# A change to a kernel

A Trainium2 kernel in raw Bass. Each change is traced through the code before it is run; then its result is given, and at the end why.

## The inputs

From the reference program:

~~~python
D_MODEL = 1024
BATCH = 1
SEQ = 256
DEPTH = 2
N_MIXERS = 2
N_RWKV_LAYERS = (DEPTH + 1) // 2
N_GMLP_LAYERS = DEPTH // 2
N_MEM = 256
RWKV_HEAD = 64
RWKV_HEADS = D_MODEL // RWKV_HEAD
LORA_DECAY = 64
LORA_AAA = 64
LORA_GATE = 160
GN_EPS = 64e-5
GMLP_CHUNK = 128
GMLP_WIDTH = 2 * D_MODEL
GMLP_GROUP_DIM = 128
GMLP_GROUPS = GMLP_WIDTH // GMLP_GROUP_DIM
XATTN_HEADS = 4
XATTN_HEAD_DIM = D_MODEL // XATTN_HEADS
D_FF = 2816
RMS_EPS = 1e-6
N_A_LAYERS = DEPTH // 2
N_B_LAYERS = DEPTH - N_A_LAYERS
A_HEADS = 8
A_KEY_DIM = 128
A_VAL_DIM = D_MODEL // A_HEADS
A_FORGET_DIM = A_HEADS * A_KEY_DIM
A_VAL_WIDTH = A_HEADS * A_VAL_DIM
A_IN_WIDTH = 2 * A_FORGET_DIM + 2 * A_VAL_WIDTH
A_CHUNK = 64
B_WINDOWS = (128, 512, 2048)
B_DILATIONS = (1, 4, 16)
B_GROUPS = 3
B_HEADS = 16
B_HEAD_DIM = D_MODEL // B_HEADS
B_QKV_WIDTH = B_GROUPS * B_HEADS * B_HEAD_DIM
B_BLOCK = 128
NUM_BUCKETS = 32
MAX_DISTANCE = 2048
EPS = 1e-6
_drawn_inputs = setup_inputs
def setup_inputs(seed=0):
    out = dict(first_inputs(seed))
    for name, value in second_inputs(seed + 1).items():
        if name != "x":
            out[name + "_2"] = value
    return out
def setup_inputs(seed=0):
    import zlib
    import numpy as np
    out = dict(_drawn_inputs(seed))
    spreads = {}
    factors = {'mem_norm': 4.624,
     'xattn_norm': 7.285,
     'rwkv_w1': 3.633,
     'rwkv_w2': 3.595,
     'rwkv_k_k': 2.846,
     'rwkv_ln_b': 6.795,
     'gmlp_v_norm': 5.664,
     'k_gain_2': 4.108,
     'b_q_gain_2': 3.857}
    for name, (base, spread) in spreads.items():
        noise = np.random.default_rng([zlib.crc32(name.encode()), seed]).standard_normal(out[name].shape)
        drawn = base * np.exp(spread * noise) if base else spread * noise
        out[name] = __import__('jax').numpy.asarray(drawn.astype(out[name].dtype))
    for name, factor in factors.items():
        out[name] = (out[name] * factor).astype(out[name].dtype)
    return out
~~~

## The kernel

This version passes the check below. Parts that the changes do not touch are left out, as marked.

~~~python
from contextlib import ExitStack
import math
import numpy as np
import concourse.bass as bass
from concourse import mybir
F32 = mybir.dt.float32
F32R = mybir.dt.float32r
I32 = mybir.dt.int32
ALU = mybir.AluOpType
ACT = mybir.ActivationFunctionType
AX = mybir.AxisListType
P = 128
T = 256
D = 1024
NC = D // P
F = 2816
FC = F // P
RING = 4
# ... lines 19 to 24 left out
    def done(self, ins, label):
        ins.then_inc(self.sem, 1)
        self.n += 1
        self.counts[label] = self.n
    def wait(self, eng, label):
        eng.wait_ge(self.sem, self.counts.get(label, 1))
# ... lines 31 to 37 left out
    at, out = 0, {}
# ... lines 39 to 53 left out
HEAD = 64
GROUPS = 3
WINDOWS, DILATIONS = (128, 512, 2048), (1, 4, 16)
BUCKETS, MAX_DISTANCE = 32, 2048
REACH = 3 * P
# ... lines 59 to 71 left out
def column_masks():
    low = (np.arange(P) < CHUNK).astype(np.float32)
    cols = [low, 1 - low, -low, low - 1, np.full(P, EPS), np.full(P, 64e-5), np.ones(P),
            low * HEAD ** -0.5, (1 - low) * HEAD ** -0.5]
    cols += [np.full(P, j == 7) for j in range(15)]
    return np.stack(cols, 1).astype(np.float32)
LOW, HIGH, NEG_LOW, NEG_HIGH, C_EPS, C_GN_EPS, C_ONE, LOW_SCALED, HIGH_SCALED, ONE_HOT = range(10)
MASKS = ["identity", "ones", "head_ones", "strict", "incl", "causal"] + [f"pair{lv}" for lv in range(7)] + ["pair0_lower", "reset"]
def bias_constants():
# ... lines 81 to 85 left out
    table = np.zeros((BUCKETS + GROUPS, REACH), np.float32)
    table[bucket, np.arange(REACH)] = 1.0
    table[:BUCKETS, dist < 0] = 0.0
    for g in range(GROUPS):
        ok = (dist >= 0) & (dist <= WINDOWS[g]) & (dist % DILATIONS[g] == 0)
        table[BUCKETS + g] = np.where(ok, 0.0, NEG)
    pick = np.kron(np.eye(GROUPS), np.ones((1, 16))).astype(np.float32)
    return table, pick
def plan(blocks):
    st = []
    for b in blocks:
# ... lines 97 to 113 left out
        elif b == "dil":
            st.extend(Stage(f"dil_{x}{g}", NC, 1, 8) for x in "kqv" for g in range(GROUPS))
# ... lines 116 to 153 left out
class Resources:
    def __init__(self, nc, ctx, io, counts):
# ... lines 156 to 171 left out
        self.sel = sb("sel", [P, NC * 16])
# ... lines 173 to 190 left out
        self.bank = [ctx.enter_context(nc.psum_tensor(f"bank{b}", [P, 512], F32)) for b in range(8)]
# ... lines 192 to 196 left out
        self.banks_freed = sem("banks_freed")
# ... lines 198 to 214 left out
        self.pe_done = Steps(sem("mixer_products"), counts.setdefault("mixer_products", {}))
        self.act_done = Steps(sem("mixer_activations"), counts.setdefault("mixer_activations", {}))
        self.dve_done = Steps(sem("mixer_vectors"), counts.setdefault("mixer_vectors", {}))
        self.pool_done = Steps(sem("mixer_pool"), counts.setdefault("mixer_pool", {}))
        self.loads_before = 0
    def at(self, name, offset, shape, dt=F32):
# ... lines 221 to 228 left out
    def col(self, i):
        return self.cols[:, i:i + 1]
class Shared:
# ... lines 232 to 282 left out
    def pe_slab(self, pe, s, bank, moving, ready=None, chunks=range(NC), first=True, whole=True, spare=3):
        k, q = self.k, s % RING
        pe.wait_ge(k.lo_ready, s + 1)
        pe.wait_ge(k.banks_freed, RING + s + 1 - spare)
# ... lines 287 to 298 left out
    def keys_hi(self, act, c):
        k = self.k
        act.activation(k.Kh[:, c, :], k.X[:, c, :], ACT.Copy, scale=k.v1("kv_norm", c)).then_inc(k.kv_hi, 1)
# ... lines 302 to 314 left out
    def pe_stage(self, pe, st, moving, ready, between=None, after_first=None, late=False, rest=False, chunks_first=False, pair=False):
        k = self.k
        def first_pair(middle):
            for chunks in (range(st.width - 1), range(st.width - 1, st.width)):
                if chunks.start and middle:
                    middle()
                for q in range(2):
                    s, last = st.base + q, chunks.stop == st.width
                    if not last:
                        pe.wait_ge(k.lo_ready, s + 1)
                        pe.wait_ge(k.banks_freed, s + 1)
# ... lines 326 to 334 left out
        def body(i, skip=0):
            for q in range(skip, RING):
                s, kg = st.base + RING * i + q, q % st.per_tile
                pe.wait_ge(k.lo_ready, s + 1)
                if kg == 0:
                    pe.wait_ge(k.banks_freed, s + 1)
# ... lines 341 to 351 left out
        def by_chunks():
            for kc in range(st.width):
                ready(0, kc)
                for q in range(RING):
                    if kc == 0:
                        pe.wait_ge(k.lo_ready, st.base + q + 1)
                        pe.wait_ge(k.banks_freed, st.base + q + 1)
# ... lines 359 to 396 left out
    def dve_project(self, dve, st, dest, scaled=True, before=None, between=None):
# ... lines 398 to 400 left out
        def body(i, ahead):
            for q in range(RING):
# ... lines 403 to 410 left out
                ins.then_inc(k.banks_freed, 1)
                self.dve_lo(dve, s + RING, q, ahead)
        run(dve, st, body, between)
    def prep(self, eng, e, src, gain, c, split=True, square=True, wait=None):
        k = self.k
        ns, nq = self.split_n[e] + c, self.square_n[e] + c
        if e == "act":
            if wait:
                wait(c)
            if split:
                eng.activation(k.Hh[:, c, :], src[:, c, :], ACT.Copy, scale=k.v1(gain, c)).then_inc(k.h_hi, 1)
            if square:
                if nq >= 2:
                    eng.wait_ge(k.sq_added, nq - 1)
                eng.activation(k.SQ[:, c % 2, :], src[:, c, :], ACT.Square).then_inc(k.sq_ready, 1)
# ... lines 426 to 447 left out
    def act_resid(self, act, st, gain, keys=False):
        k, split = self.k, gain not in UNSPLIT
        for c in range(NC):
# ... lines 451 to 453 left out
            if gain:
                self.prep(act, "act", k.X, gain, c, split,
                          wait=lambda _: act.wait_ge(k.banks_freed, RING + s + st.per_tile))
# ... lines 457 to 464 left out
    def dve_resid(self, dve, st, coef, gain, keys=False):
        k, split = self.k, gain not in UNSPLIT
        late = st.per_tile == 1
        def prepare(c):
            dve.wait_ge(k.banks_freed, RING + st.base + (c + 1) * st.per_tile)
            self.prep(dve, "dve", k.X, gain, c, split)
        for c in range(NC):
            s = st.base + c * st.per_tile
            dve.wait_ge(k.slab_used, s + st.per_tile)
            dve.scalar_tensor_tensor(k.X[:, c, :], k.bank[s % RING][:, :T], coef, k.X[:, c, :],
                                     ALU.mult, ALU.add).then_inc(k.banks_freed, st.per_tile)
# ... lines 476 to 486 left out
    def norm(self, eng, e, then=None):
# ... lines 488 to 494 left out
        elif e == "act":
# ... lines 496 to 498 left out
            eng.activation(k.STD[:], k.bank[4][:, :T], ACT.Sqrt, bias=k.col(C_EPS), scale=1.0 / D).then_inc(k.std_ready, 1)
# ... lines 500 to 505 left out
    def norm_exp(self, eng, e):
        k, n = self.k, self.norm_n[e]
        if e == "act":
            eng.wait_ge(k.ss_ready, n + 1)
            eng.activation(k.STD[:], k.bank[4][:, :T], ACT.Ln, bias=k.col(C_EPS), scale=1.0 / D).then_inc(k.std_ready, 1)
            eng.wait_ge(k.std_ready, n + 1)
            eng.activation(k.R[:], k.STD[:], ACT.Exp, scale=-0.5).then_inc(k.rstd_ready, 1)
        self.norm_n[e] += 1
class FeedForward:
# ... lines 515 to 521 left out
        done = 2 + FC * self.n
# ... lines 523 to 545 left out
    def dve(self, dve):
# ... lines 547 to 552 left out
        def body(i, ahead):
            for j in range(2):
# ... lines 555 to 562 left out
                dve.tensor_tensor(k.up[:, j, :], k.bank[2 * j + 1][:, :T], k.R[:], ALU.mult).then_inc(k.banks_freed, 2)
                dve.wait_ge(k.silu_done, g + 3)
                dve.wait_ge(k.banks_freed, RING + s + 2)
# ... lines 566 to 575 left out
class Memory:
# ... lines 577 to 583 left out
        s, half = i // 2, i % 2
# ... lines 585 to 591 left out
    def pe_values(self, pe):
        k = self.k
        for b in range(4):
            pe.wait_ge(k.banks_freed, RING + self.st.base + NC + 2 * b + 2)
# ... lines 596 to 609 left out
    def dve_slab(self, dve, s):
        sh, k, st = self.sh, self.k, self.st
        at, q = st.base + s, s % RING
# ... lines 613 to 616 left out
        dve.tensor_tensor(out, k.bank[q][:, :T], k.R[:], ALU.mult).then_inc(k.banks_freed, 1)
# ... lines 618 to 625 left out
class CrossAttention:
    HEADS, DH = 4, 256
    def __init__(self, sh, name, nxt):
# ... lines 629 to 632 left out
        self.Q = k.at(n + "Q", a, [P, NC, T])
# ... lines 634 to 638 left out
    def pe(self, pe):
        sh, k, n = self.sh, self.k, self.name
        sh.pe_first_stage(pe, self.sq)
        def scores(h):
            pe.wait_ge(k.banks_freed, RING + self.sq.base + 2 * h + 2)
# ... lines 644 to 648 left out
            for half in range(2):
                for c in range(2):
                    ins = pe.matmul(k.bank[4 + h % 2][:, half * T:(half + 1) * T],
                                    self.Q[:, 2 * h + c, half * P:(half + 1) * P], k.memk[:, 2 * h + c, :],
# ... lines 653 to 682 left out
    def act(self, act):
# ... lines 684 to 686 left out
        def exponentials(h):
# ... lines 688 to 690 left out
            for half in range(2):
                ins = act.activation(self.E[:, h % 2, half, :], k.bank[4 + h % 2][:, half * T:(half + 1) * T], ACT.Exp,
                                     bias=self.st[:, h, 1, half:half + 1], scale=1.0 / 16,
# ... lines 694 to 707 left out
    def dve(self, dve):
        sh, k, n = self.sh, self.k, self.name
        sh.norm(dve, "dve")
        sh.dve_project(dve, self.sq, lambda i, q: self.Q[:, bass.ds(RING * i + q, 1), :].rearrange("p a t -> p (a t)"))
# ... lines 712 to 736 left out
class GatedMlp:
# ... lines 738 to 798 left out
    def act(self, act):
# ... lines 800 to 806 left out
        def gelu(s):
            act.wait_ge(k.banks_freed, RING + st.base + s + 1)
            act.activation(self.VU[:, s, :], self.TMP[:, s % RING, :], ACT.Gelu_apprx_tanh).then_inc(k.gelu_done, 1)
        def square(s):
# ... lines 811 to 813 left out
            k.act_done.done(act.activation(self.SQ[:, s % 2, :], self.V[:, s, :], ACT.Square), f"g.sq{s}")
        def deviation():
            act.preload_act_table(ACT.Sqrt)
            k.pe_done.wait(act, "g.ss")
            k.act_done.done(act.activation(k.STD[:], k.bank[4][:, :T], ACT.Sqrt, bias=k.col(C_EPS), scale=1.0 / (2 * D)), "g.std")
# ... lines 819 to 844 left out
    def dve(self, dve):
# ... lines 846 to 848 left out
        def slab(s):
            dve.wait_ge(k.slab_used, st.base + s + 1)
            dve.wait_ge(k.gelu_done, s + 1)
            dve.tensor_tensor(self.TMP[:, s % RING, :], k.bank[s % RING][:, :T], k.R[:], ALU.mult).then_inc(k.banks_freed, 1)
# ... lines 853 to 861 left out
        def scale(g):
# ... lines 863 to 889 left out
        for u in range(G):
# ... lines 891 to 895 left out
            if 0 <= u - 2 < 8:
                scale(2 * (u - 2))
                scale(2 * (u - 2) + 1)
# ... lines 899 to 924 left out
class Hgrn2:
    H = 8
    def __init__(self, sh, name, nxt):
# ... lines 928 to 931 left out
        self.Q, self.CUM, self.K, self.V, self.G = (big(n, a + 8 * KB * j) for j, n in enumerate(("Q", "CUM", "K", "V", "G")))
# ... lines 933 to 935 left out
        self.S = k.at("hS", 24 * KB, [P, 2 * self.H, P])
# ... lines 937 to 941 left out
    def pe(self, pe):
# ... lines 943 to 946 left out
        for b in range(4):
            pe.wait_ge(k.banks_freed, RING + sh.stage["hgrn_g"].base)
# ... lines 949 to 955 left out
        def gram(label, left, right, count):
            nonlocal n
            for b in range(count // 4):
# ... lines 959 to 963 left out
                else:
                    pe.wait_ge(k.banks_freed, RING + sh.stage["hgrn_g"].base + NC)
# ... lines 966 to 975 left out
        gram(n, lambda u: self.K[:, u // 2, (u % 2) * P:(u % 2 + 1) * P],
             lambda u: self.Q[:, u // 2, (u % 2) * P:(u % 2 + 1) * P], 2 * H)
# ... lines 978 to 1012 left out
    def act(self, act):
# ... lines 1014 to 1019 left out
        def project(x, dst=None):
            st = sh.stage[f"hgrn_{x}"]
            def silu(i, q):
                act.wait_ge(k.banks_freed, RING + st.base + RING * i + q + 1)
# ... lines 1024 to 1026 left out
        def decays(n):
# ... lines 1028 to 1031 left out
            d(act.activation(v[:, :, :b], v[:, :, :b], ACT.Exp, scale=-1.0), f"h.el{n}")
        project("q", self.Q)
        project("f")
        act.wait_ge(k.banks_freed, RING + sh.stage["hgrn_f"].base + NC)
        d(act.activation(self.LV[1][:], self.CUM[:], ACT.Sigmoid), "h.sig")
        d(act.activation(self.K[:], self.CUM[:], ACT.Sigmoid, scale=-1.0), "h.nsig")
        project("i")
        k.dve_done.wait(act, "h.f7")
        d(act.activation(self.LV[1][:], self.LV[1][:], ACT.Ln), "h.lnf")
# ... lines 1041 to 1052 left out
        d(act.activation(a[:, :, :P], a[:, :, :P], ACT.Exp, scale=-1.0), f"h.el{n}")
        for b in range(4):
# ... lines 1055 to 1058 left out
            d(act.activation(self.LV[0][:, sl, :], ps, ACT.Square), f"h.osq{b}")
        k.pe_done.wait(act, "h.oss")
        d(act.activation(self.S8[:], k.bank[0][:H, :T], ACT.Sqrt, bias=k.cols[:H, C_EPS:C_EPS + 1], scale=1.0 / P), "h.ostd")
# ... lines 1062 to 1066 left out
    def dve(self, dve):
        sh, k, H, C = self.sh, self.k, self.H, self.C
        def d(ins, label):
            k.dve_done.done(ins, label)
            k.dve_done.wait(dve, label)
# ... lines 1072 to 1094 left out
        def multiply(n, lv):
            b = 1 << lv
            a, q, kk = view(self.LV[n % 3], b), view(self.Q, b), view(self.K, b)
# ... lines 1098 to 1113 left out
        project("q", self.Q)
# ... lines 1115 to 1148 left out
        k.dve_done.done(dve.tensor_tensor(a[:, :, P:], a[:, :, P:], self.Q[:, :, P:], ALU.mult), f"h.lvr{n + 1}")
# ... lines 1150 to 1166 left out
                k.dve_done.done(dve.tensor_tensor(self.Y[:, sl, :], self.Y[:, sl, :], k.bank[b][:].rearrange("p (h t) -> p h t", h=2),
                                                  ALU.mult), f"h.o32{b}")
            if b:
                k.act_done.wait(dve, f"h.oh{b - 1}")
                sl = slice(2 * b - 2, 2 * b)
                k.dve_done.done(dve.tensor_tensor(self.Ol[:, sl, :], self.Y[:, sl, :], self.Oh[:, sl, :].bitcast(F32), ALU.subtract),
                                f"h.ol{b - 1}")
        sh.dve_resid(dve, sh.stage["hgrn_o"], 1.0, self.next_gain)
class Dilated:
    ORDER = tuple((x, g) for x in "kqv" for g in range(GROUPS))
    def __init__(self, sh, name, nxt):
        self.sh, self.k, self.next_gain = sh, sh.k, nxt
        k, a = sh.k, sh.k.A0
        nc = k.nc
        self.base = sh.stage["dil_k0"].base
        self.so = sh.stage["dil_o"]
        self.K = [k.at(f"dK{z}", a + 3 * z * KB, [P, GROUPS, T]) for z in range(2)]
        self.RK = k.at("dRK", a + 6 * KB, [P, GROUPS, T])
        self.KSQ = k.at("dKSQ", a + 9 * KB, [P, GROUPS, T])
        self.Q = [k.at(f"dQ{z}", a + (12 + 3 * z) * KB, [P, GROUPS, T]) for z in range(2)]
        self.QSQ = k.at("dQSQ", a + 18 * KB, [P, GROUPS, T])
        self.VF = k.at("dVF", a + 21 * KB, [P, GROUPS, T])
        self.VT = k.at("dVT", a + 24 * KB, [P, 2, GROUPS, P])
        self.S = k.at("dS", a + 27 * KB, [P, 2, 9, P])
        self.OS = [k.at(f"dOS{z}", a + (36 + 3 * z) * KB, [P, 2, P]) for z in range(2)]
        self.st = k.at("dst", a + 37 * KB, [P, 4, 2, 2])
        self.RQ = k.at("dRQ", a + 37 * KB + 64, [P, 2, 2, GROUPS, 2])
        self.GG = k.at("dGG", a + 37 * KB + 192, [P, GROUPS])
        self.RR = k.at("dRR", a + 38 * KB, [P, T])
        self.B = [k.at(f"dB{z}", (86 + 6 * z) * KB, [P, 2, GROUPS, T]) for z in range(2)]
        self.BT = k.at("dBT", 98 * KB, [BUCKETS + GROUPS, REACH])
        self.BL = k.at("dBL", 99 * KB + 512, [BUCKETS + GROUPS, 48])
        self.BR = k.at("dBR", 100 * KB, [48, REACH])
        self.PT = k.at("dPT", 102 * KB, [P, 2, 9, P])
        self.Oh = k.at("dOh", 32 * KB, [P, NC, T], F32R)
        self.Ol = k.at("dOl", 111 * KB, [P, NC, T], F32R)
        self.bias = nc.dram_tensor("dil_bias", (48, REACH), F32).ap()
        self.loads = 32 + k.loads_before
        k.loads_before += 32
    def slab(self, c, x, g):
        return self.base + 9 * c + self.ORDER.index((x, g))
    def bank(self, s):
        return self.k.bank[(s - self.base) % 3]
    def bank_o(self, u):
        return self.k.bank[3 if u < 2 * NC - 1 else 4]
    def sp(self, sp):
        sh, k = self.sh, self.k
        for c in range(NC):
            for x, g in self.ORDER:
                s = self.slab(c, x, g)
                sp.wait_ge(k.lo_ready, s - (RING - 1))
                sh.sp_slab(sp, s % RING, sh.stage[f"dil_{x}{g}"].row + c)
    def pe(self, pe):
        sh, k = self.sh, self.k
        n = sh.split_n["pe"]
        sh.split_n["pe"] += NC
        for c in range(NC):
            for i, (x, g) in enumerate(self.ORDER):
                s = self.slab(c, x, g)
                if x == "q":
                    sh.pe_slab(pe, s, self.bank(s), lambda kc: (k.Hh[:, kc, :], k.Hl[:, kc, :]),
                               (lambda kc: pe.wait_ge(k.h_lo, n + kc + 1)) if c == g == 0 else None)
                else:
                    sh.pe_slab(pe, s, self.bank(s), lambda kc: (k.Kh[:, kc, :], k.Kl[:, kc, :]),
                               (lambda kc: pe.wait_ge(k.kv_lo, kc + 1)) if c == i == 0 else None)
                if c == 0 and i == 0:
                    pe.wait_ge(k.mixer_loads, self.loads)
                    k.pe_done.done(pe.matmul(k.bank[7][:48, :REACH], self.BL[:], self.BT[:], start=True, stop=True), "d.bias")
                if c == 0 and i == 1:
                    sh.norm(pe, "pe")
                if c and i == 0:
                    self.pe_values(pe, c - 1)
                    self.pe_transposes(pe, 2 * c - 2)
                if c and i == 1:
                    self.pe_scores(pe, 2 * c - 1)
                if c and i == 2:
                    self.pe_output(pe, 2 * c - 2)
                if i == 3:
                    self.pe_key_sums(pe, c)
                if c and i == 4:
# ... lines 1247 to 1254 stand in the diff
        ready = lambda kc: k.dve_done.wait(pe, f"d.ol{kc}")
        s, last = self.so.base, NC - 1
        self.pe_values(pe, last)
        self.pe_transposes(pe, 2 * last)
        sh.pe_slab(pe, s, k.bank[0], moving, ready, chunks=range(last - 1), whole=False)
        self.pe_scores(pe, 2 * last + 1)
        sh.pe_slab(pe, s + 1, k.bank[1], moving, chunks=range(last - 1), whole=False)
        self.pe_output(pe, 2 * last)
        self.pe_heads(pe, last - 1)
        sh.pe_slab(pe, s + 2, k.bank[2], moving, chunks=range(last - 1), whole=False)
        k.dve_done.wait(pe, f"d.o{2 * last}")
        sh.pe_slab(pe, s + 3, k.bank[3], moving, chunks=range(last - 1), whole=False, spare=RING)
        self.pe_transposes(pe, 2 * last + 1)
        for m in range(4):
            sh.pe_slab(pe, s + m, k.bank[m], moving, ready, chunks=range(last - 1, last), first=False, whole=False, spare=RING)
        self.pe_output(pe, 2 * last + 1)
        self.pe_heads(pe, last)
        for m in range(4):
            sh.pe_slab(pe, s + m, k.bank[m], moving, ready, chunks=range(last, NC), first=False, spare=RING)
        for m in range(4, NC):
            sh.pe_slab(pe, s + m, k.bank[m % RING], moving, spare=RING)
    def pe_key_sums(self, pe, c):
        k = self.k
        k.act_done.wait(pe, f"d.ksq{c}")
        k.act_done.wait(pe, f"d.vt{c - 1}" if c else "d.bias")
        if c:
            k.dve_done.wait(pe, f"d.o{2 * c - 2}")
        if c >= 3:
            k.dve_done.wait(pe, f"d.ol{c - 3}")
        for g in range(GROUPS):
            out = k.bank[7][:, g * T:(g + 1) * T] if g < 2 else k.bank[3][:, :T]
            ins = pe.matmul(out, k.head_ones, self.KSQ[:, g, :], start=True, stop=True)
        k.pe_done.done(ins, f"d.ks{c}")
    def pe_values(self, pe, c):
        k = self.k
        k.dve_done.wait(pe, f"d.v{c}")
        k.act_done.wait(pe, f"d.rq{c}")
        if c:
            k.dve_done.wait(pe, f"d.o{2 * c - 1}")
        if c >= 2:
            k.dve_done.wait(pe, f"d.ol{c - 2}")
        for half in range(2):
            for g in range(GROUPS):
                j = GROUPS * half + g
# ... lines 1299 to 1305 stand in the diff
        if u:
            k.act_done.wait(pe, f"d.pt{u - 1}")
# ... lines 1308 to 1325 stand in the diff
    def pe_transposes(self, pe, u):
        k = self.k
        k.act_done.wait(pe, f"d.exp{u}")
        for j in range(9):
            ins = pe.transpose(k.bank[4 + j // 4][:, (j % 4) * P:(j % 4 + 1) * P], self.S[:, u % 2, j, :], k.ident)
        k.pe_done.done(ins, f"d.t{u}")
    def pe_output(self, pe, u):
# ... lines 1333 to 1340 stand in the diff
            n = GROUPS * (half + 1)
            for j in range(n):
                g, key_half = (j, 0) if half == 0 else (j // 2, j % 2)
                ins = pe.matmul(out, self.PT[:, e, 3 * half + j, :], self.VT[:, key_half, g, f], start=j == 0, stop=j == n - 1)
        k.pe_done.done(ins, f"d.o{u}")
    def pe_heads(self, pe, c):
        k = self.k
        k.dve_done.wait(pe, f"d.o{2 * c + 1}")
        k.act_done.wait(pe, f"d.rk{c + 2}" if c + 2 < NC else f"d.vt{NC - 1}")
        if c == NC - 1:
            k.dve_done.wait(pe, f"d.ol{c - 1}")
        for half in range(2):
            ins = pe.transpose(k.bank[7][:, half * P:(half + 1) * P], self.OS[c % 2][:, half, :], k.ident)
        k.pe_done.done(ins, f"d.ot{c}")
    def act(self, act):
        sh, k = self.sh, self.k
        d = lambda ins, label: k.act_done.done(ins, label)
        act.dma_start(self.BT[:], k.io["bias_table"]).then_inc(k.mixer_loads, 16)
        act.dma_start(self.BL[:], k.io["bias_rows"]).then_inc(k.mixer_loads, 16)
        for c in range(NC):
            for i, (x, g) in enumerate(self.ORDER):
                s = self.slab(c, x, g)
                sh.act_hi(act, s + RING, s % RING, 8, s // RING + 1)
                if c == 0 and i == 1:
                    k.pe_done.wait(act, "d.bias")
                    d(act.activation(self.BR[:], k.bank[7][:48, :REACH], ACT.Copy), "d.bias")
                    k.act_done.wait(act, "d.bias")
                    act.dma_start(self.bias, self.BR[:]).then_inc(k.mixer_stores, 16)
                    sh.norm(act, "act")
                    act.preload_act_table_set("natural_log_exp_and_others")
                    act.wait_ge(k.rstd_ready, sh.norm_n["act"])
                    d(act.activation(self.RR[:], k.R[:, ::-1], ACT.Copy), "d.rr")
                if c == 0 and i == 3:
                    act.wait_ge(k.mixer_stores, 16)
                    self.act_load(act, 0)
                if c and i == 0:
                    self.act_probabilities(act, 2 * c - 2)
                    self.act_values(act, c - 1)
                if i == 2:
                    k.dve_done.wait(act, f"d.kraw{c}")
                    d(act.activation(self.KSQ[:], self.K[c % 2][:], ACT.Square), f"d.ksq{c}")
                if c and i == 2:
                    self.act_exp(act, 2 * c - 1)
                if i == 3:
                    self.act_key_scales(act, c)
                if i == 3 and c + 1 < NC:
# ... lines 1387 to 1395 stand in the diff
                    self.act_query_scales(act, c)
                if i == 7:
                    self.act_exp(act, 2 * c)
        last = NC - 1
        self.act_probabilities(act, 2 * last)
        self.act_values(act, last)
        self.act_exp(act, 2 * last + 1)
        self.act_heads(act, last - 1)
        self.act_probabilities(act, 2 * last + 1)
        self.act_heads(act, last)
        sh.act_resid(act, self.so, self.next_gain)
    def act_load(self, act, c):
        k = self.k
        if c >= 2:
            k.dve_done.wait(act, f"d.add{2 * (c - 2) + 1}")
        for e in range(2):
            src = bass.AP(self.bias.tensor, (2 * c + e) * REACH, [[1, P], [16 * REACH, GROUPS], [1, T]])
            act.dma_start(self.B[c % 2][:, e], src).then_inc(k.pair_loaded[c % 2], 16)
    def act_key_scales(self, act, c):
        k = self.k
        k.pe_done.wait(act, f"d.ks{c}")
        eps = k.col(C_EPS)
        k.act_done.done(act.activation(self.RK[:, :2, :].rearrange("p g t -> p (g t)"), k.bank[7][:], ACT.Ln, bias=eps,
                                       scale=1.0 / HEAD), f"d.lk{c}")
        k.act_done.done(act.activation(self.RK[:, 2, :], k.bank[3][:, :T], ACT.Ln, bias=eps, scale=1.0 / HEAD), f"d.lk{c}")
        k.act_done.wait(act, f"d.lk{c}")
# ... lines 1422 to 1430 stand in the diff
        k = self.k
        k.pe_done.wait(act, f"d.vt{c}")
        flat = self.VT[:].rearrange("p h g f -> p (h g f)")
        k.act_done.done(act.activation(flat[:, :512], k.bank[7][:], ACT.Copy), f"d.vt{c}")
        k.act_done.done(act.activation(flat[:, 512:], k.bank[3][:, :T], ACT.Copy), f"d.vt{c}")
    def act_exp(self, act, u):
        k, e = self.k, u % 2
        k.dve_done.wait(act, f"d.nmax{u}")
        for half in range(2):
            s = self.S[:, e, 3 * half:3 + 6 * half, :]
            k.act_done.done(act.activation(s, s, ACT.Exp, bias=self.st[:, 1, e, half:half + 1],
                                           accum_out=self.st[:, 2, e, half:half + 1]), f"d.exp{u}")
    def act_probabilities(self, act, u):
        k = self.k
        k.pe_done.wait(act, f"d.t{u}")
        for b, n in ((0, 4), (1, 4), (2, 1)):
            k.act_done.done(act.activation(self.PT[:, u % 2, 4 * b:4 * b + n, :],
                                           k.bank[4 + b][:, :n * P].rearrange("p (a t) -> p a t", a=n), ACT.Copy), f"d.pt{u}")
    def turned(self):
        return self.k.bank[7][:, :T].rearrange("p (h t) -> p h t", h=2)[:, :, ::-1]
    def out(self, t, c):
        return t[:, c, :].rearrange("p (h t) -> p h t", h=2)
    def act_heads(self, act, c):
        k = self.k
        k.pe_done.wait(act, f"d.ot{c}")
        k.act_done.done(act.activation(self.out(self.Oh, c), self.turned(), ACT.Copy), f"d.oh{c}")
    def dve(self, dve):
        sh, k = self.sh, self.k
        d = lambda ins, label: k.dve_done.done(ins, label)
        kg, qg = (k.vec[:, COL[n]:COL[n] + GROUPS] for n in ("k_gain", "q_gain"))
        d(dve.scalar_tensor_tensor(self.GG[:], kg, HEAD ** -0.5, qg, ALU.mult, ALU.mult), "d.gg")
        for c in range(NC):
            z = c % 2
            for i, (x, g) in enumerate(self.ORDER):
                s = self.slab(c, x, g)
                if c == 0 and x == "q" and g == 0:
                    k.act_done.wait(dve, "d.rr")
                dve.wait_ge(k.slab_used, s + 1)
                bank = self.bank(s)[:, :T]
                if x == "k":
                    ins = dve.tensor_tensor(self.K[z][:, g, :], bank, k.RKV[:], ALU.mult)
                elif x == "q":
                    ins = dve.tensor_tensor(self.Q[z][:, g, :], bank[:, ::-1], self.RR[:], ALU.mult)
                else:
                    ins = dve.tensor_tensor(self.VF[:, g, :], bank, k.RKV[:], ALU.mult)
                ins.then_inc(k.banks_freed, 1)
                if g == GROUPS - 1:
                    dve.wait_ge(k.banks_freed, RING + s + 1)
                    d(dve.engine_nop(), {"k": f"d.kraw{c}", "q": f"d.qraw{c}", "v": f"d.v{c}"}[x])
                sh.dve_lo(dve, s + RING, s % RING, 8)
                if c == 0 and i == 1:
                    sh.norm(dve, "dve")
                if c and i == 1:
                    self.dve_bias(dve, 2 * c - 1)
                if c and i == 2:
                    self.dve_normalize(dve, 2 * c - 2)
                if i == 4:
                    self.dve_keys(dve, c)
                if i == 6:
                    self.dve_bias(dve, 2 * c)
                if c >= 2 and i == 6:
                    self.dve_heads(dve, c - 2)
                if c and i == 7:
                    self.dve_normalize(dve, 2 * c - 1)
        last = NC - 1
        self.dve_bias(dve, 2 * last + 1)
        self.dve_normalize(dve, 2 * last)
        self.dve_heads(dve, last - 1)
        self.dve_normalize(dve, 2 * last + 1)
        self.dve_heads(dve, last)
        sh.dve_resid(dve, self.so, 1.0, self.next_gain)
    def dve_keys(self, dve, c):
        k = self.k
        k.act_done.wait(dve, f"d.rk{c}")
        for g in range(GROUPS):
            x = self.K[c % 2][:, g, :]
            k.dve_done.done(dve.scalar_tensor_tensor(x, x, self.GG[:, g:g + 1], self.RK[:, g, :], ALU.mult, ALU.mult), f"d.k{c}")
    def dve_bias(self, dve, u):
        k, c, e = self.k, u // 2, u % 2
        dve.wait_ge(k.pair_loaded[c % 2], 32 * (c // 2 + 1))
        k.act_done.wait(dve, f"d.rq{c}")
        k.pe_done.wait(dve, f"d.s{u}")
        s, B, R = self.S[:, e], self.B[c % 2][:, e], self.RQ[:, c % 2]
        for g in range(GROUPS):
# ... lines 1515 to 1521 left out
        for half in range(2):
# ... lines 1523 to 1526 left out
    def dve_normalize(self, dve, u):
# ... lines 1528 to 1532 left out
        for half in range(2):
            k.dve_done.done(dve.tensor_scalar(self.OS[u // 2 % 2][:, half, e * HEAD:(e + 1) * HEAD],
                                              self.bank_o(u)[:, half * HEAD:(half + 1) * HEAD],
# ... lines 1536 to 1541 left out
class Rwkv7:
# ... lines 1543 to 1547 left out
    def __init__(self, sh, name, nxt):
# ... lines 1549 to 1586 left out
        self.AX = [k.at(f"rAX{z}", (s + 16 * z + 10) * KB, [P, 2, 4, HEAD]) for z in range(2)]
# ... lines 1588 to 1616 left out
        for x, bank, cols in (("g", 7, slice(0, 128)), ("h", 4, slice(128, 160))):
# ... lines 1618 to 1752 left out
    def pe_before(self, pe, c):
        k, z, AR = self.k, c % 2, self.ar(c)
        def l():
# ... lines 1756 to 1758 left out
            elif c:
                k.dve_done.wait(pe, "r.max2")
                k.dve_done.wait(pe, "r.g2b0")
                pe.wait_ge(k.banks_freed, RING + self.st["v"].base + 5)
# ... lines 1763 to 1777 left out
        def g1():
            if c == 0:
                pe.wait_ge(k.banks_freed, RING + self.st["v"].base)
            elif c == 1:
                pe.wait_ge(k.banks_freed, RING + self.st["v"].base + 6)
# ... lines 1783 to 1789 left out
        def t1():
            if c >= 2:
                k.dve_done.wait(pe, f"r.ys{c - 2}")
            elif c:
                k.act_done.wait(pe, "r.t10")
                pe.wait_ge(k.banks_freed, RING + self.st["v"].base + 8)
            else:
                pe.wait_ge(k.banks_freed, RING + self.st["v"].base + 1)
# ... lines 1798 to 1801 left out
        def t2():
            if c >= 2:
                k.dve_done.wait(pe, f"r.ht{c - 2}")
            elif c:
                k.act_done.wait(pe, "r.t20")
                pe.wait_ge(k.banks_freed, RING + self.st["v"].base + 7)
# ... lines 1808 to 1825 left out
    def pe_invert(self, pe, c):
# ... lines 1827 to 1829 left out
        for lv in range(1, self.LEVELS + 1):
# ... lines 1831 to 1837 left out
            def e(lv=lv, a=a):
                if lv == 1:
                    if c == 0:
                        pe.wait_ge(k.banks_freed, RING + self.st["v"].base + 3)
# ... lines 1842 to 1954 left out
    def act(self, act):
# ... lines 1956 to 1983 left out
        for n in range(12):
# ... lines 1985 to 1991 left out
            else:
                dst, b = (self.SIG, "w0") if kind == "w" else (self.A, "a0")
                for j in range(2):
                    c = 2 * pair + j
                    d(act.activation(dst[:, c, :], k.bank[4 + n % 4][:, j * T:(j + 1) * T], ACT.Sigmoid, bias=k.v1(b, c)), f"r.l2{n}")
        split("v", self.XV)
        act.preload_act_table_set("natural_log_exp_and_others")
        for s in range(NC):
            self.act_high(act, "k", s)
            if s == 1:
                act.wait_ge(k.banks_freed, RING + st["k"].base + 1)
# ... lines 2003 to 2018 left out
    def act_keys(self, act, p):
# ... lines 2020 to 2023 left out
        d(act.activation(self.SQ[:], self.K[:, p, :], ACT.Square, scale=k.v1("k_k", p)), f"r.sq{p}")
        d(act.activation(self.KN[:], self.K[:, p, :], ACT.Copy, scale=k.v1("k_k", p)), f"r.kn{p}")
        d(act.activation(self.TA[:], self.A[:, p, :], ACT.Identity, bias=self.OMA[:, p:p + 1], scale=k.v1("k_a", p)), f"r.ta{p}")
        d(act.activation(self.NA[:], self.A[:, p, :], ACT.Copy, scale=-1.0), f"r.na{p}")
# ... lines 2028 to 2030 left out
    def act_decays(self, act, p):
# ... lines 2032 to 2036 left out
        d(act.activation(self.PPX[:, :, 1:], self.CS[:].rearrange("p (j t) -> p j t", j=4), ACT.Exp, scale=-self.DECAY), f"r.p{p}")
        d(act.activation(self.PI[:], self.CS[:], ACT.Exp, scale=self.DECAY), f"r.pinv{p}")
    def act_key_norm(self, act, p):
# ... lines 2040 to 2042 left out
        d(act.activation(self.SS[:], self.SS[:], ACT.Ln), f"r.lnk{p}")
        k.act_done.wait(act, f"r.lnk{p}")
        d(act.activation(self.SS[:], self.SS[:], ACT.Exp, scale=-0.5), f"r.rn{p}")
        d(act.activation(self.PT[:, p, :], self.PPX[:, :, CHUNK], ACT.Copy), f"r.pt{p}")
    def act_round(self, act, n):
# ... lines 2048 to 2050 left out
        after, before, pre, post = 0 <= a < NC, 0 <= b < NC, p < NC, 0 <= o < NC
# ... lines 2052 to 2064 left out
        if post:
            k.dve_done.wait(act, f"r.yc{o}")
            d(act.activation(self.YSQ[:], self.YC[:], ACT.Square), f"r.ysq{o}")
# ... lines 2068 to 2082 left out
        if post:
            k.pe_done.wait(act, f"r.var{o}")
            d(act.activation(self.RS[:], k.bank[6][:, :T], ACT.Ln, bias=k.col(C_GN_EPS), scale=1.0 / HEAD), f"r.lny{o}")
            k.act_done.wait(act, f"r.lny{o}")
            d(act.activation(self.RS[:], self.RS[:], ACT.Exp, scale=-0.5), f"r.rs{o}")
# ... lines 2088 to 2108 left out
        if before:
            k.pe_done.wait(act, f"r.t2{b}")
            src = k.bank[6][:].rearrange("p (k h f) -> p h k f", k=2, h=2)
            d(act.activation(self.BKT[z][:, 0:2, :, :], src, ACT.Copy, scale=k.col(LOW)), f"r.t2{b}")
            d(act.activation(self.BKT[z][:, 2, :, :], src[:, 0, :, :], ACT.Copy, scale=k.col(HIGH)), f"r.t2{b}")
# ... lines 2114 to 2118 left out
        def d(ins, label):
            k.dve_done.done(ins, label)
# ... lines 2121 to 2223 left out
    def dve_slab(self, dve, x, s):
        k = self.k
        dve.wait_ge(k.slab_used, self.st[x].base + s + 1)
        bank, out = (s % RING, self.K) if x == "k" else (self.VALUE_BANKS[s], self.V)
        dve.tensor_copy(out[:, s, :], k.bank[bank][:, :T]).then_inc(k.banks_freed, 1)
# ... lines 2229 to 2246 left out
    def dve_finish(self, dve, o):
        k = self.k
        def yc():
# ... lines 2250 to 2253 left out
            k.dve_done.done(dve.scalar_tensor_tensor(self.YC[:].rearrange("p (h t) -> p h t", h=2), ps, -1.0 / HEAD, self.ar(o)[:, :, 0, :],
# ... lines 2255 to 2364 left out
        def d(ins, label):
            k.pool_done.done(ins, label)
            k.pool_done.wait(pool, label)
# ... lines 2368 to 2422 left out
def program(nc, io, blocks, counts):
    with ExitStack() as ctx:
# ... lines 2425 to 2434 left out
        def _(sp):
# ... lines 2436 to 2447 left out
            sp.wait_ge(k.banks_freed, RING + sh.n_slabs)
# ... lines 2449 to 2457 left out
        def _(act):
            for dst, src in ((k.vec, "vec"), (k.cols, "cols")):
                act.dma_start(dst[:], io[src]).then_inc(k.loaded, 16)
            for dst, src in ((k.masks, "masks"), (k.sel, "sel")):
# ... lines 2462 to 2477 left out
        def _(dve):
            dve.sem_inc(k.banks_freed, RING)
# ... lines 2480 to 2513 left out
def lay_out(a, blocks):
# ... lines 2515 to 2540 left out
    for g in range(GROUPS):
        w[f"dil_q{g}"] = a["b_w_q_2"][0][:, g * D:(g + 1) * D]
        w[f"dil_k{g}"] = a["w_kv_2"][:, g * D:(g + 1) * D]
        w[f"dil_v{g}"] = a["w_kv_2"][:, (GROUPS + g) * D:(GROUPS + g + 1) * D]
# ... lines 2545 to 2565 left out
def extra_layout(out, a):
# ... lines 2567 to 2577 left out
    feature = np.arange(D) // HEAD
    out["to_heads"] = (np.arange(16)[:, None] == feature[None]).reshape(16, NC, P).astype(np.float32)
    out["sel"] = (feature.reshape(NC, P, 1) == np.arange(16)).transpose(1, 0, 2).reshape(P, NC * 16).astype(np.float32)
# ... lines 2581 to 2592 left out
~~~

## The check

Each version is built for the chip and then run in the instruction-level simulator with its race detector on. The run must end, and the outputs must be finite and agree with the reference within bounds. A version can fail by a data race, a semaphore race, a deadlock, NaN or inf, wrong values, a read of memory that it has not written, or a refusal by the build. The simulator fills memory that was never written with NaN and refuses most reads of bytes that still belong to an earlier tile.

## Change 1, to the kernel above

~~~diff
--- before.py
+++ after.py
@@ -1247,8 +1247,10 @@
                     self.pe_transposes(pe, 2 * c - 1)
                 if c >= 2 and i == 5:
                     self.pe_heads(pe, c - 2)
+                if 4 <= i <= 6:
+                    self.pe_query_sums(pe, c, i - 4)
                 if i == 6:
-                    self.pe_scores(pe, 2 * c, sums=True)
+                    self.pe_scores(pe, 2 * c)
                 if c and i == 7:
                     self.pe_output(pe, 2 * c - 1)
         moving = lambda kc: (self.Oh[:, kc, :], self.Ol[:, kc, :])
@@ -1299,7 +1301,15 @@
                 out = k.bank[7][:, j * P:(j + 1) * P] if j < 4 else k.bank[3][:, (j - 4) * P:(j - 3) * P]
                 ins = pe.transpose(out, self.VF[:, g, half * P:(half + 1) * P], k.ident)
         k.pe_done.done(ins, f"d.vt{c}")
-    def pe_scores(self, pe, u, sums=False):
+    def pe_query_sums(self, pe, c, g):
+        k = self.k
+        k.act_done.wait(pe, f"d.qsq{c}.{g}")
+        for half in range(2):
+            at = T + 2 * (GROUPS * half + g)
+            ins = pe.matmul(k.bank[3][:, at:at + 2], self.QSQ[:, g, (1 - half) * P:(2 - half) * P], k.sel[:, 0:2],
+                            start=True, stop=True)
+        k.pe_done.done(ins, f"d.qs{c}.{g}")
+    def pe_scores(self, pe, u):
         k, c, e = self.k, u // 2, u % 2
         k.dve_done.wait(pe, f"d.k{c}")
         k.dve_done.wait(pe, f"d.qraw{c}")
@@ -1308,18 +1318,8 @@
         else:
             pe.wait_ge(k.rstd_ready, self.sh.norm_n["pe"])
         f, z = slice(e * HEAD, (e + 1) * HEAD), c % 2
-        if sums:
-            k.act_done.wait(pe, f"d.qsq{c}")
-            k.act_done.wait(pe, f"d.rk{c}")
         for g in range(GROUPS):
             b, o = 4 + g // 2, (g % 2) * T
-            if sums:
-                for half in range(2):
-                    at = 2 * (GROUPS * half + g)
-                    ins = pe.matmul(k.bank[3][:, at:at + 2], self.QSQ[:, g, (1 - half) * P:(2 - half) * P], k.sel[:, 0:2],
-                                    start=True, stop=True)
-                if g == GROUPS - 1:
-                    k.pe_done.done(ins, f"d.qs{c}")
             pe.matmul(k.bank[b][:, o:o + T], self.Q[z][f, g, :P], self.K[z][f, g, :], start=True, stop=True)
             ins = pe.matmul(k.bank[6][:, g * P:(g + 1) * P], self.Q[z][f, g, P:], self.K[z][f, g, :P], start=True, stop=True)
         k.pe_done.done(ins, f"d.s{u}")
@@ -1333,8 +1333,6 @@
         k, c, e = self.k, u // 2, u % 2
         k.act_done.wait(pe, f"d.vt{c}")
         k.act_done.wait(pe, f"d.pt{u}")
-        if e and c + 1 < NC:
-            k.act_done.wait(pe, f"d.rq{c + 1}")
         f = slice(e * HEAD, (e + 1) * HEAD)
         for half in range(2):
             out = self.bank_o(u)[:, half * HEAD:(half + 1) * HEAD]
@@ -1387,9 +1385,11 @@
                     self.act_load(act, c + 1)
                 if c and i == 4:
                     self.act_probabilities(act, 2 * c - 1)
-                if i == 5:
-                    k.dve_done.wait(act, f"d.qraw{c}")
-                    d(act.activation(self.QSQ[:], self.Q[c % 2][:], ACT.Square), f"d.qsq{c}")
+                if x == "q":
+                    act.wait_ge(k.banks_freed, RING + s + 1)
+                    if c:
+                        k.pe_done.wait(act, f"d.qs{c - 1}.{g}")
+                    d(act.activation(self.QSQ[:, g, :], self.Q[c % 2][:, g, :], ACT.Square), f"d.qsq{c}.{g}")
                 if c >= 2 and i == 5:
                     self.act_heads(act, c - 2)
                 if i == 6:
@@ -1422,9 +1422,9 @@
         k.act_done.done(act.activation(self.RK[:], self.RK[:], ACT.Exp, scale=-0.5), f"d.rk{c}")
     def act_query_scales(self, act, c):
         k = self.k
-        k.pe_done.wait(act, f"d.qs{c}")
+        k.pe_done.wait(act, f"d.qs{c}.{GROUPS - 1}")
         r = self.RQ[:, c % 2].rearrange("p h g e -> p (h g e)")
-        k.act_done.done(act.activation(r, k.bank[3][:, :12], ACT.Ln, bias=k.col(C_EPS), scale=1.0 / HEAD), f"d.lq{c}")
+        k.act_done.done(act.activation(r, k.bank[3][:, T:T + 12], ACT.Ln, bias=k.col(C_EPS), scale=1.0 / HEAD), f"d.lq{c}")
         k.act_done.wait(act, f"d.lq{c}")
         k.act_done.done(act.activation(r, r, ACT.Exp, scale=-0.5), f"d.rq{c}")
     def act_values(self, act, c):
~~~

### Trace

1. The hunks, in order.
- H1, `pe` loop: adds `pe_query_sums(pe, c, i - 4)` at i = 4, 5, 6; `pe_scores` at i == 6 loses `sums=True`.
- H2: new `pe_query_sums`. It waits on `d.qsq{c}.{g}`, writes `bank[3][:, at:at + 2]` with `at = T + 2 * (GROUPS * half + g)`, reads `QSQ[:, g]` and `sel[:, 0:2]`, and labels `d.qs{c}.{g}`.
- H3, `pe_scores`: removes the waits on `d.qsq{c}` and `d.rk{c}`, the sum matmuls into `bank[3][:, 0:12]`, and the label `d.qs{c}`.
- H4, `pe_output`: removes the wait on `d.rq{c + 1}` for odd u.
- H5, `act` loop: the Square of `Q` is split per group at i = 3, 4, 5, each with a wait on `banks_freed` and on `d.qs{c - 1}.{g}`.
- H6, `act_query_scales`: waits on `d.qs{c}.2` and reads `bank[3][:, T:T + 12]`.

2. Indices and operands. `ORDER` is k0 k1 k2 q0 q1 q2 v0 v1 v2, so q is i = 3..5 and PE handles group g at i = 4 + g. `at` runs 256, 258, 260 for half 0 and 262, 264, 266 for half 1. Columns 256..267 are all written before `d.qs{c}.2`, in the (h g e) order that `RQ` expects, and lie inside the 512 columns of the bank. Each is a single matmul with `start=True, stop=True`. A start clears bits and leaves data alone, so earlier sums survive later starts. No unwritten column is read.

3. Is `Q[:, g]` written before the new Square? DVE writes it at slab s with `ins.then_inc(k.banks_freed, 1)`. The counter starts at RING (`dve.sem_inc(k.banks_freed, RING)`), so slab s brings it to RING + s + 1. That is the value ScalarE waits for, and the value DVE itself waits for before `d.qraw{c}`. The read is ordered.

4. `QSQ[:, g]` reuse. The write for trip c waits on `d.qs{c - 1}.{g}`, the completion of the matmuls that read it. PE reads after `d.qsq{c}.{g}`. Both directions close.

5. Can the new waits form a cycle? ScalarE at i = 3 needs DVE slab 9c+3, which needs PE's slab at i = 3. That slab precedes `pe_key_sums` and needs `lo_ready` from earlier DVE iterations, fed by `act_hi` calls four slabs back. PE at i = 4 needs `d.qsq{c}.0`, issued after `act_key_scales`, which needs `d.ks{c}` from PE's i = 3. ScalarE at i = 4 runs `act_probabilities(2c - 1)` on `d.t{2c - 1}`, which PE issues at i = 4 before the query sums. PE at i = 5 and 6 needs Squares from ScalarE's i = 4 and 5. Every wait points backwards, so no deadlock appears.

6. Removed wait `d.rk{c}` (H3). It kept the sums from overwriting `bank[3][:, :T]` while `act_key_scales` read it. The Square `d.qsq{c}.0` follows `act_key_scales` at i = 3, which holds `k.act_done.wait(act, f"d.lk{c}")`. So PE's wait on `d.qsq{c}.0` covers the `Ln` read of bank 3. Closed.

7. New bank 3 writes at i = 4 against DVE. `dve_normalize(2c - 2)` reads bank 3 at DVE's i = 2. `pe_key_sums` at PE's i = 3 waits on `d.o{2 * c - 2}` from DVE, which precedes the sums. For the previous trip, `pe_values(c - 1)` waits on `d.o{2c - 3}` and `d.rq{c - 1}`. `act_values(c - 1)` reads bank 3 at i = 0, and `pe_key_sums` waits on `d.vt{c - 1}`. All earlier readers are finished.

8. Removed wait `d.rq{c + 1}` (H4). At loop trip C, i = 7, PE runs `pe_output(2C - 1)`; there u is odd and the removed wait was `d.rq{C}`. `bank_o(u)` is bank 3 for u < 15, and the writes go to columns 0..63 and 64..127. ScalarE's `act_query_scales(C)` at i = 6 reads `bank[3][:, 256:268]` on all 128 partitions. The bytes are now disjoint, but the bank and the quadrants are the same. The Trainium skill, page "PSUM — Partial Sum Buffer", states that a TensorE write and a ScalarE read on one bank and quadrant collide even at disjoint columns, and that guards go by bank rather than by address.

9. Does any other wait order them? Trip C = 1, PE sequence after `d.qs1.2` at i = 6:
- `pe_scores(2)` waits on DVE `d.k1`, DVE `d.qraw1` and ScalarE `d.pt1`. `d.pt1` is ScalarE's i = 4. `d.k1` follows `d.rk1`, ScalarE's i = 3. Neither reaches i = 6.
- The i = 7 slab s = base + 16 waits on `lo_ready >= s + 1`. It is raised by `dve_lo(dve, s + RING, ...)` at DVE's i = 3, fed by `act_hi` at ScalarE's i = 3.
- The same slab waits on `banks_freed >= RING + s + 1 - 3`, which slab s − 3 gives: DVE's i = 4.
- `pe_output(1)` waits on `d.vt0` (ScalarE i = 0) and `d.pt1` (ScalarE i = 4).
DVE's `dve_bias(2)` does wait on `d.rq1`, but at DVE's i = 6, and PE waits on nothing that late before the output matmuls. Lines 287 to 298 of `pe_slab` are left out; the printed waits give no such order. The `Ln` labelled `d.lq1` and the matmuls of `d.o1` are therefore both released by PE's progress through i = 6, with no edge between them.

10. The same gap recurs for C = 2..7 (u = 3..13, all below 15, all bank 3). Trip C = 0 has no `pe_output` in the loop. After the loop, `pe_values(7)` waits on `d.rq7` ahead of `pe_output(14)`, and u = 15 uses bank 4. For even u, `pe_output(2c - 2)` at i = 2 follows `pe_values(c - 1)`, which waits on `d.rq{c - 1}`.

11. Values, apart from a collision. `pe_output` starts clear the bits of bank 3 but leave columns 256..267 intact. The two halves run one group after the other, with no query sum between them. `dve_normalize(2C - 1)` reads bank 3 after `d.o`, on DVE's i = 7, after `dve_bias(2C)` has waited on `d.rq{C}`, so it does not overlap ScalarE's read. The arithmetic is unchanged.

12. Weighing. Reads are of written bytes, semaphore values match, and no cycle exists. One unordered pair stands on every schedule: ScalarE's read of `bank[3][:, T:T + 12]` and PE's write of `bank[3][:, :128]` in `pe_output(2C - 1)`, first at C = 1. The bytes are disjoint, so the finding rests on the bank-level rule, which the check counts as a data race. In time the short `Ln` may often finish during `pe_scores` and the slab, which leaves some room for a pass. The forecast is a PSUM bank conflict on bank 3.

Verdict before the run: it fails with a data race (chance of passing: 22 in 100).

### Result

The version failed with a data race.

~~~text
PsumBankConflict: PSUM bank conflict (core 0): PE WRITE(bank3) and the earlier Activation READ(bank3) both use PSUM bank 3, partitions 0-31, and nothing orders them: the earlier instruction is Activation instruction #1569 and engine PE is only synchronized with Activation instructions through #1567.
Prior Instruction I-5174 : ACT Activation wait:S[mixer_products]>=378 out=[dt.float32@dRQ_186_set+12:[[24, 128], [1, 12]]] in=[dt.float32@bank3_set+256:[[512, 128], [1, 12]], dt.float32@cols_set+4:[[24, 128], [1, 1]], 0.015625, 0] func=ActivationFunctionType.Ln  update:S[mixer_activations]++1
Current Instruction I-20381 :  PE Matmult wait:S[mixer_activations]>=330 out=[dt.float32@bank3_set:[[512, 128], [1, 64]]] in=[dt.float32@dVT_181_set+64:[[768, 128], [1, 64]], dt.float32@dPT_194_set+1152:[[2304, 128], [1, 128]]] start_tensor_calc=True stop_tensor_calc=False tile_size=(128, 128) tile_position=(0, 0) 
~~~

## Trying a fix

Step 9 found this: #1569 is the `Ln` `d.lq1` (`dRQ+12`, `bank3+256`), and the PE matmul (`dVT+64`, `dPT+1152`) is `pe_output(1)`, synchronized only through #1567. Restoring the wait on `d.rq{c + 1}` for odd u also covers the repeats of step 10.

~~~diff
--- before.py
+++ after.py
@@ -1334,4 +1334,6 @@
         k.act_done.wait(pe, f"d.vt{c}")
         k.act_done.wait(pe, f"d.pt{u}")
+        if e and c + 1 < NC:
+            k.act_done.wait(pe, f"d.rq{c + 1}")
         f = slice(e * HEAD, (e + 1) * HEAD)
         for half in range(2):
~~~

PE at i = 7 now starts `pe_output(2c - 1)` only after `d.rq{c}`, which follows the `Ln` read of bank 3. ScalarE needs only `d.qs{c}.2` for it, already issued by PE at i = 6, so no cycle appears. The per-group sums and their columns stay. A second conflict on bank 3 could have been hidden, but the key-sum waits cover the earlier readers, and `d.o{2c - 1}` guards the next `pe_values`. Omitted slab code leaves a small doubt. Chance of passing: 91 in 100.

The patched version passed the check.

The run confirms that the restored wait orders the pair and that per-group sums pass; the patched version was not run on a chip. It cures the fault, giving up H4 and its overlap of `pe_output` with the query scales. Waiting on `d.lq{c + 1}` would order the `Ln` too, untried. The forecast's "needs only `d.qs{c}.2`" is false: ScalarE also waits on its own `d.lq{c}` before the `Exp`, and at i = 6 it first runs `act_hi`, whose body is left out. That the run ended shows that no cycle arose there.

## Why change 1 failed

The Trainium skill, page "PSUM — Partial Sum Buffer", gives the deciding rule: a bank × quadrant is guarded as a whole, whatever the columns. Before the change, `k.act_done.wait(pe, f"d.rq{c + 1}")` protected the output matmuls. On a chip, an overlap in time raises `PSUM_COLLISION`, and the reader mostly gets wrong data. How often the two overlap was not run.

The trace in hindsight. Steps 8 and 9 decided it, and both hold. Step 9 did not list PE's wait on `d.qsq1.2`, likely its latest link to ScalarE; it also falls short of the `Ln`. Steps 5 and 9 rested on the left-out bodies of `act_hi`, `dve_lo` and `pe_slab`; for step 9 the message confirms that they do not order this pair, and for step 5 the patched version keeps the same waits and ends. Step 6's closure is borne out as well: the patched version has no wait on `d.rk{c}` ahead of the first query sums, those of g = 0, and passes. Step 12's doubt is settled: the checker objects to missing synchronization, so a short `Ln` finishing early does not help.

To carry over. When a change moves PSUM data to other columns of the same bank and drops a wait because the bytes no longer overlap, check that accesses by any two of TensorE, ScalarE and VectorE to the same bank and quadrant are still ordered.
